# A change to a kernel

A Trainium2 kernel in raw Bass. Each change is traced through the code before it is run; then its result is given, and at the end why.

## The inputs

From the reference program:

~~~python
D_MODEL = 1024
BATCH = 1
SEQ = 2048
DEPTH = 1
DEC_BATCH = 8
DEC_SEQ = 16
PAST_LEN = 1024
CHUNK = 64
WINDOW = 128
WINDOW_CHUNKS = WINDOW // CHUNK
HEAD_DIM = 64
N_Q_HEADS = 8
N_KV_HEADS = 2
GROUP = N_Q_HEADS // N_KV_HEADS
ATTN_WIDTH = N_Q_HEADS * HEAD_DIM
KV_WIDTH = N_KV_HEADS * HEAD_DIM
CONV_CH = 512
CONV_K = 31
FFN_K = 3
D_FF = 2816
N_BUCKETS = 32
MAX_DISTANCE = 128
RMS_EPS = 1e-6
LN_EPS = 1e-5
NEG = -1e30
IN_SIZES = (ATTN_WIDTH, KV_WIDTH, KV_WIDTH, CONV_CH, CONV_CH, D_MODEL, D_MODEL)
IN_WIDTH = sum(IN_SIZES)
IN_SPLITS = tuple(int(s) for s in np.cumsum(IN_SIZES)[:-1])
kernel_name = "hybrid_swa_conformer_convffn_stream_step"
_drawn_inputs = setup_inputs
def setup_inputs(seed: int = 0) -> dict:
    key = jax.random.key(seed)
    ks = iter(jax.random.split(key, 40))
    f32 = jnp.float32
    def nrm(shape, scale):
        return jax.random.normal(next(ks), shape, f32) * scale
    def gain(shape):
        return 1.0 + nrm(shape, 0.05)
    L = DEPTH
    return {
        "x_prompt": nrm((BATCH, SEQ, D_MODEL), 1.0),
        "x_sample": nrm((DEC_BATCH, DEC_SEQ, D_MODEL), 1.0),
        "cache_k": nrm((L, DEC_BATCH, WINDOW, N_KV_HEADS, HEAD_DIM), 1.0),
        "cache_v": nrm((L, DEC_BATCH, WINDOW, N_KV_HEADS, HEAD_DIM), 1.0),
        "cache_conv": nrm((L, DEC_BATCH, CONV_K - 1, CONV_CH), 0.5),
        "cache_ffn": nrm((L, DEC_BATCH, FFN_K - 1, D_FF), 1.0),
        "c_prompt": nrm((BATCH, D_MODEL), 1.0),
        "c_sample": nrm((DEC_BATCH, D_MODEL), 1.0),
        "rel_table": nrm((N_BUCKETS, N_Q_HEADS), 0.5),
        "w_ada": nrm((L, D_MODEL, 6 * D_MODEL), 0.5 * D_MODEL ** -0.5),
        "b_ada": nrm((L, 6 * D_MODEL), 0.02),
        "g_pre_mix": gain((L, D_MODEL)),
        "g_post_mix": gain((L, D_MODEL)),
        "g_pre_ffn": gain((L, D_MODEL)),
        "g_post_ffn": gain((L, D_MODEL)),
        "w_in": nrm((L, D_MODEL, IN_WIDTH), D_MODEL ** -0.5),
        "sinks": nrm((L, N_Q_HEADS), 1.0),
        "w_o_attn": nrm((L, ATTN_WIDTH, D_MODEL), ATTN_WIDTH ** -0.5),
        "conv_w": nrm((L, CONV_K, CONV_CH), CONV_K ** -0.5),
        "conv_b": nrm((L, CONV_CH), 0.02),
        "ln_g": gain((L, CONV_CH)),
        "ln_b": nrm((L, CONV_CH), 0.02),
        "w_pw": nrm((L, CONV_CH, D_MODEL), CONV_CH ** -0.5),
        "w_out": nrm((L, D_MODEL, D_MODEL), D_MODEL ** -0.5),
        "w_gate": nrm((L, D_MODEL, D_FF), D_MODEL ** -0.5),
        "w_up": nrm((L, D_MODEL, D_FF), D_MODEL ** -0.5),
        "ffn_conv_w": nrm((L, FFN_K, D_FF), FFN_K ** -0.5),
        "ffn_conv_b": nrm((L, D_FF), 0.02),
        "w_down": nrm((L, D_FF, D_MODEL), D_FF ** -0.5),
    }
def setup_inputs(seed=0):
    import zlib
    import numpy as np
    out = dict(_drawn_inputs(seed))
    spreads = {}
    factors = {'g_post_mix': 3.793,
     'g_post_ffn': 4.095,
     'sinks': 8.0,
     'conv_b': 5.339,
     'ln_g': 3.453,
     'ln_b': 8.0,
     'ffn_conv_b': 8.0}
    for name, (base, spread) in spreads.items():
        noise = np.random.default_rng([zlib.crc32(name.encode()), seed]).standard_normal(out[name].shape)
        drawn = base * np.exp(spread * noise) if base else spread * noise
        out[name] = __import__('jax').numpy.asarray(drawn.astype(out[name].dtype))
    for name, factor in factors.items():
        out[name] = (out[name] * factor).astype(out[name].dtype)
    return out
~~~

## The kernel

This version passes the check below. Parts that the changes do not touch are left out, as marked.

~~~python
from contextlib import ExitStack, contextmanager
import numpy as np
import concourse.bass as bass
from concourse import mybir
ALU = mybir.AluOpType
ACT = mybir.ActivationFunctionType
AX = mybir.AxisListType
F32 = mybir.dt.float32
F16 = mybir.dt.float16
P = 128
D = 1024
KD = D // P
# ... lines 13 to 19 left out
SQ = 16
# ... lines 21 to 29 left out
BLOCK = (352, 352, 384)
# ... lines 31 to 36 left out
U_IN, U_MIX, U_OUT, U_UP, U_DOWN, UNITS = 0, 30, 38, 46, 90, 106
# ... lines 38 to 40 left out
def events(*kinds, chosen=lambda kind, g, b: True):
    order = [("pre", 0, 0)]
    for g in range(GROUPS):
        order += [("pre", g, 1)] + [(k, g, b) for k in ("mean", "var") for b in range(2)]
        order += [(k, g, b) for b in range(2) for k in ("post", "ffn")]
        if g + 1 < GROUPS:
            order.append(("pre", g + 1, 0))
        order += [("end", g, b) for b in range(2)]
    return {e: n + 1 for n, e in enumerate(e for e in order if e[0] in kinds and chosen(*e))}
def not_early(kind, g, b):
    return kind != "pre" or g == 0 or b == 1
SUM = events("pre", "mean", "var", "post", "ffn", "end")
ROOT = events("pre", "var", "post", "ffn", "end")
ACC = events("pre", "mean", "var", "post", "ffn", "end", chosen=not_early)
SQUARED = events("pre", "var", chosen=not_early)
# ... lines 56 to 59 left out
def pieces(g, b):
    lo, hi = b * BLOCK[g], (b + 1) * BLOCK[g]
    if SAMPLE[g] and b == 1:
        return [(lo, PROMPT[g] - lo, False), (PROMPT[g], SAMPLE[g], True)]
    return [(lo, hi - lo, False)]
def streaming_layer(nc, x, w8, w11, w_ada, b_ada, cond, gains, rel, onehot, headmask, identity, sinks, sinks_s,
# ... lines 66 to 68 left out
    with ExitStack() as ctx:
# ... lines 70 to 76 left out
        ps_score = bank("ps_score", [P, 2, 512])
# ... lines 78 to 103 left out
        scratch = [w.rearrange("p (k t) -> p k t", k=KD) for w in (yc_words[:, :], shared[:, 15360:18432])]
        squares_first = [xres_words[:, n * 3072:(n + 1) * 3072].rearrange("p (k t) -> p k t", k=KD) for n in range(2)]
        squares_later = shared[:, 12288:15360].rearrange("p (k t) -> p k t", k=KD)
# ... lines 107 to 116 left out
        newt, acc, acc_next = (small[:, n, :] for n in (0, 2, 4))
# ... lines 118 to 174 left out
        sq_ready = sem("sq_ready")
# ... lines 176 to 180 left out
        ss_acc = sem("ss_acc")
        ss_mm = sem("ss_mm")
# ... lines 183 to 190 left out
        x1_sq = sem("x1_sq")
        y_ready = sem("y_ready")
# ... lines 193 to 215 left out
        dve_own = sem("dve_own")
        dve_conv = sem("dve_conv")
        pool_own = sem("pool_own")
        act_own = sem("act_own")
        block = ctx.enter_context(nc.Block())
        class Own:
# ... lines 222 to 232 left out
            def loop(self, lo, hi, steps):
                at = self.n
                with self.eng.Fori(lo, hi) as i:
                    self.extra = (i - lo) * steps
# ... lines 237 to 239 left out
                self.n = at + steps * (hi - lo)
# ... lines 241 to 255 left out
        def store_y(sp, g, b):
            c0, c1 = b * BLOCK[g], (b + 1) * BLOCK[g]
# ... lines 258 to 271 left out
        def _(sp):
            for dst, src in firsts:
                sp.dma_start(dst, src).then_inc(first_in, 16)
            def load_x(g, b, again=False):
                c = slice(b * BLOCK[g], (b + 1) * BLOCK[g])
                src = x[:, :, START[g] + c.start:START[g] + c.stop]
                dst = xres[:, :, c] if again else scratch[b][:, :, 0:BLOCK[g]]
# ... lines 279 to 307 left out
            for g in range(GROUPS):
                if g > 0:
                    for s in range(2):
                        sp.wait_ge(w_lo, g * UNITS + s - 1)
# ... lines 312 to 314 left out
                    for b in range(2):
                        sp.wait_ge(y_ready, 2 * (g - 1) + b + 1)
                        store_y(sp, g - 1, b)
                def units8(lo, hi, late=False):
                    with sp.Fori(lo, hi) as i:
                        for s in range(2):
                            sp.wait_ge(w_lo, g * UNITS + 2 * i + s - 1)
                            unit8(2 * i + s, s)
                        if late:
                            late_units(i)
                for lo, hi in ((1, U_OUT // 2), (U_OUT // 2, U_DOWN // 2)):
                    if lo > 1:
                        sp.wait_ge(yc_ready, 2 * g + 2)
                        sp.wait_ge(att_ready, ITEM0[g + 1])
                        for b in range(2):
                            load_x(g, b, again=True)
                    if g == 0 and lo == 1:
                        units8(lo, LATE_PAIR + 1)
                        late_units(LATE_PAIR)
                        units8(LATE_PAIR + 1, LATE_PAIR + ADA_LATE // 4, True)
                        units8(LATE_PAIR + ADA_LATE // 4, hi)
                    elif g == 0:
                        units8(lo, U_UP // 2 + 1)
                        sp.wait_ge(mm, out_passes(0, 1, KD))
                        for n in range(2):
                            sp.dma_start(ada_last[:, 4 * n:4 * n + 4],
                                         w_ada[5 * KD + 4 * n:5 * KD + 4 * n + 4, :, :, :]
                                         .rearrange("u p k n -> p u k n")).then_inc(ada_in[n], 16)
                        units8(U_UP // 2 + 1, hi)
                    else:
                        units8(lo, hi)
                for lo, hi in ((0, 2), (2, KD)):
                    if lo > 0 and g < GROUPS - 1:
                        sp.wait_ge(gelu_ready, 2 * (g + 1) * FT)
                        load_x(g + 1, 0)
                    with sp.Fori(lo, hi) as i:
                        for s in range(2):
                            sp.wait_ge(w_lo, g * UNITS + U_DOWN + 2 * i + s - 1)
                            sp.dma_start(raw[:, s, :, :],
                                         w11[bass.ds(2 * i + s, 1), :, :, :].rearrange("u p k n -> p (u k) n"))\
                              .then_inc(w_in[s], 16)
            for b in range(2):
                sp.wait_ge(y_ready, 2 * (GROUPS - 1) + b + 1)
                store_y(sp, GROUPS - 1, b)
            last = PROMPT[2]
            for dst, src in ((kp, kk[:, CHUNK + last - 128:CHUNK + last]), (vp, vv[:, CHUNK + last - 128:CHUNK + last]),
                             (ffnp, ffn_tail[:, :, :]), (ffns, ffn_tail_s[:, :, :, :]),
                             (convp, glu[:, :, last:last + TAPS - 1]),
                             (k_new, ks[:, :, CHUNK:SKEYS]), (v_new, vw[:, :, CHUNK:SKEYS]),
                             (convs, glu_s[:, :, :, SQ:SQ + TAPS - 1]),
                             (k_old, cache_k), (v_old, cache_v)):
                sp.dma_start(dst, src).then_inc(stored, 16)
            sp.wait_ge(stored, 16 * OUTPUTS)
        @block.gpsimd
        def _(pool):
            def low(unit, s, nk, n=None):
# ... lines 371 to 395 stand in the diff
        @block.tensor
        def _(pe):
            def split_product(out, s, kw, nk, moving, k0, cols, start, stop, parts=None, at=None, aside=None):
                if parts is None:
                    parts = whl[:, s]
                for k in range(nk):
                    for wpart, xpart in ((0, 0), (0, 1), (1, 0)):
                        w = parts[:, wpart, kw + k, :] if len(parts.shape) == 4 else \
                            parts[:, :, wpart, kw + k, :].rearrange("p o c -> p (o c)")
                        ins = pe.matmul(out, w, moving[:, xpart, k0 + k, cols],
                                        start=start and k == 0 and wpart + xpart == 0,
                                        stop=stop and k == nk - 1 and wpart == 1)
                    if k == at:
                        aside()
                return ins
            def column_sums(g, kind, b):
                B = BLOCK[g]
                pe.wait_ge(ss_acc, ACC[kind, g, b])
                pe.matmul(ps_score[:, b, 0:B], ones[:, :], acc[:, b * B:(b + 1) * B], start=True, stop=True)\
                  .then_inc(ss_mm, 1)
            def token_sums(g, kind, b):
                B, Q = BLOCK[g], BLOCK[g] // 4
                if kind == "pre" and b == 0 and g > 0:
                    pe.wait_ge(next_sum, KD * g)
                    src = acc_next[:, 0:B]
                else:
                    pe.wait_ge(ss_acc, ACC[kind, g, b])
                    src = acc[:, b * B:(b + 1) * B]
                for c in range(4):
                    ins = pe.matmul(ps_score[0:Q, b, 384 + c:385 + c], src[:, Q * c:Q * c + Q], ones[:, 0:1],
                                    start=True, stop=True)
                ins.then_inc(ss_mm, 1)
            def spread(g, kind, b):
                Q = BLOCK[g] // 4
                pe.wait_ge(diag_ready, ROOT[kind, g, b])
                for c in range(4):
                    ins = pe.matmul(ps_score[:, b, Q * c:Q * c + Q], ones[0:Q, :], diag[0:Q, c, 0:Q],
                                    start=True, stop=True)
                ins.then_inc(rstd_ready, 1)
            def psum_free(g, tile, b, parity):
                if isinstance(tile, int) and g * TILES + tile < 2:
                    return
                pe.wait_ge(free[parity], read_done(g, tile - 2, parity, b))
            def plain(g, unit, tile, parity, b, at=None, aside=None):
                pe.wait_ge(w_lo, g * UNITS + unit + 1)
                psum_free(g, tile, b, parity)
                cols = slice(b * BLOCK[g], (b + 1) * BLOCK[g])
                split_product(main[:, 2 * parity + b, 0:BLOCK[g]], parity, 0, KD, hm, 0, cols,
                              True, True, at=at, aside=aside).then_inc(mm, 1)
            def item_operands(item):
                pe.wait_ge(staged, item + 1)
                if not isinstance(item, int) or item > 0:
                    pe.wait_ge(att_ready, item)
            def item_scores(g, n):
# ... lines 450 to 493 left out
            for n in range(ADA_PAIRS):
                if n == 2:
                    token_sums(0, "pre", 0)
                if n == 4:
                    spread(0, "pre", 0)
# ... lines 499 to 502 left out
                for k in range(KD):
                    ins = pe.matmul(out, silu_c[:, k, :], ada_raw[n % ADA_SLOTS][:, :, k, :],
                                    start=(k == 0), stop=(k == KD - 1))
                ins.then_inc(ada_mm, 1)
            pe.wait_ge(ada_copied, ADA_PAIRS)
            for u in range(2 * KD):
                ins = pe.transpose(ps_score[:, 1, NVEC * u:NVEC * u + NVEC], ada_rows[:, P * u:P * u + P],
                                   ident[0:NVEC, 0:NVEC])
            ins.then_inc(ada_turned, 1)
            pe.wait_ge(tables_in, 16 * len(tables))
            for w in range(0, P, 4):
                if w == P // 2:
                    token_sums(0, "pre", 1)
                for half in range(2):
                    ins = pe.matmul((ps_av, ps_pt)[w // 64][64 * half:64 * half + 64, 8 * (w % 64):8 * (w % 64) + 32],
                                    oh_sb[:, 127 - w:127 - w + CHUNK, 0], rel_sb, start=True, stop=True)
            ins.then_inc(bias_mm, 1)
            def sample_bias():
                pe.wait_ge(tables_done, 1)
                for w in range(0, SKEYS, 4):
                    ins = pe.matmul((ps_av, ps_pt)[w // 64][:, 8 * (w % 64):8 * (w % 64) + 32],
                                    oh_sb[:, 127 - w:127 - w + SQ, :].rearrange("p x r -> p (x r)"), rel_sb,
                                    start=True, stop=True)
                ins.then_inc(bias_mm, 1)
            def last_product(n):
                pe.wait_ge(ada_in[n // 4], 16 * (ada_before(n // 4) + ADA_LATE // 4 + 1))
                for k in range(KD):
                    ins = pe.matmul(ps_pt[:, NVEC * n:NVEC * n + NVEC], ada_last[:, n, k, :], silu_c[:, k, :],
                                    start=(k == 0), stop=(k == KD - 1))
                if n == KD - 1:
                    ins.then_inc(ada_mm, 1)
            def late_product(i, half, s):
                pe.wait_ge(ada_in[s], 16 * (i - LATE_PAIR + 1 + ada_before(s)))
                at = 256 + NVEC * (4 * (i - LATE_PAIR - 4 * half) + s)
                for k in range(KD):
                    ins = pe.matmul(ps_score[:, half, bass.ds(at, NVEC)],
                                    ada_late[s][:, k, :], silu_c[:, k, :], start=(k == 0), stop=(k == KD - 1))
                ins.then_inc(ada_mm, 1)
            PROMPT_ITEM = (item_scores, item_transpose, item_output)
            def pair(g, n, kinds=None, late=None):
                def between(part, slots):
                    if kinds:
                        kinds[part](g, n - 5)
                    if late is not None:
                        for s in slots:
                            late_product(n, late, s)
                plain(g, 2 * n, 2 * n, 0, 0)
                between(0, ())
                plain(g, 2 * n, 2 * n, 0, 1)
                plain(g, 2 * n + 1, 2 * n + 1, 1, 0)
                between(1, (0, 1))
                plain(g, 2 * n + 1, 2 * n + 1, 1, 1)
                between(2, (2, 3))
# ... lines 556 to 561 stand in the diff
                for unit in range(2):
                    plain(g, unit, unit, unit, 0)
                pe.wait_ge(h_ready, 4 * g + 2)
                for unit in range(2):
                    plain(g, unit, unit, unit, 1)
                if g == 0:
                    sample_bias()
                late = 0 if g == 0 else None
                with pe.Fori(1, 5) as i:
                    pair(g, i, late=late)
                if g == 0:
                    pe.wait_ge(tables_done, 2)
                    with pe.Fori(5, 7) as i:
                        pair(g, i, PROMPT_ITEM, late=1)
                with pe.Fori(7 if g == 0 else 5, 12) as i:
                    pair(g, i, PROMPT_ITEM)
                plain(g, 24, 24, 0, 0)
                item_scores(g, 7)
                plain(g, 24, 24, 0, 1)
                plain(g, 25, 25, 1, 0)
                item_transpose(g, 7)
                for b in range(2):
                    column_sums(g, "mean", b)
                plain(g, 25, 25, 1, 1)
                item_output(g, 7)
                plain(g, 26, 26, 0, 0)
                item_scores(g, 8)
                plain(g, 26, 26, 0, 1)
                item_transpose(g, 8)
                plain(g, 27, 27, 1, 0)
                item_output(g, 8)
                item_scores(g, 9)
                plain(g, 27, 27, 1, 1)
                item_transpose(g, 9)
                item_output(g, 9)
                for b in range(2):
                    token_sums(g, "var", b)
                plain(g, 28, 28, 0, 0)
                for b in range(2):
                    spread(g, "var", b)
                plain(g, 28, 28, 0, 1)
                pe.wait_ge(ln_ready, 2 * g + 2)
                (item_scores if g < GROUPS - 1 else sample_scores)(g, 10)
                plain(g, 29, 29, 1, 0)
                (item_transpose if g < GROUPS - 1 else sample_transpose)(g, 10)
                plain(g, 29, 29, 1, 1)
                (item_output if g < GROUPS - 1 else sample_output)(g, 10)
                if g == GROUPS - 1:
                    sample_scores(g, 11)
                    sample_transpose(g, 11)
                    sample_output(g, 11)
                def mix(m, s):
                    pe.wait_ge(w_lo, g * UNITS + U_MIX + m + 1)
                    for half, src in ((0, att), (1, yc)):
                        if half == 1:
                            pe.wait_ge(yc_ready, 2 * g + 2)
                        for b in range(2):
                            psum_free(g, T_MIX + 2 * m + half, b, half)
                            split_product(main[:, 2 * half + b, 0:B], s, 4 * half, 4, src, 0,
                                          slice(b * B, (b + 1) * B), True, True).then_inc(mm, 1)
# ... lines 622 to 625 left out
                def out_pass(b, n, s, slot, first):
                    pe.wait_ge(free[s], g * TILES + T_OUT + KD // 2 * b + first)
                    split_product(main[:, 2 * s + b, 0:B], s, 0, KD, hm, 0, slice(b * B, (b + 1) * B), True, True,
                                  w_out_parts[:, slot]).then_inc(mm, 1)
                pe.wait_ge(mg_lo, g * 2 * KD + 2 * KD - 1)
                for n in range(2):
                    pe.wait_ge(w_lo, g * UNITS + U_OUT + n + 1)
                    out_pass(0, n, n, w_out_slot(n), 0)
                with pe.Fori(1, 4) as i:
                    for s in range(2):
                        pe.wait_ge(w_lo, g * UNITS + U_OUT + 2 * i + s + 1)
# ... lines 637 to 662 left out
                def down_half(m, parity, s):
                    pe.wait_ge(f_lo, 2 * (g * FT + KMAX * (s + 1)))
                    pe.wait_ge(w_lo, g * UNITS + U_DOWN + 2 * m + s + 1)
                    for b in range(2):
# ... lines 667 to 669 left out
                        split_product(main[:, 2 * parity + b, 0:B], s, 0, KMAX, f, KMAX * s,
                                      slice(b * B, (b + 1) * B), s == 0, s == 1,
                                      at=5 if final else None,
                                      aside=lambda: token_sums(g, "end", 0)).then_inc(mm, 1)
# ... lines 674 to 678 left out
                if g < GROUPS - 1:
                    token_sums(g + 1, "pre", 0)
                down_half(6, 0, 1)
                down_half(7, 1, 0)
                if g < GROUPS - 1:
                    spread(g + 1, "pre", 0)
                down_half(7, 1, 1)
                spread(g, "end", 0)
                token_sums(g, "end", 1)
                spread(g, "end", 1)
        @block.scalar
        def _(act):
            own = Own(act, act_own)
            def high(g, unit, s, nk, steps, n=None):
                act.wait_ge(w_in[s], 8 * (g * UNITS + unit - s) + 16)
                if steps is not None:
                    act.wait_ge(mm, steps)
                dst = whl[:, s, 0, 0:nk, :] if n is None else w_out_parts[:, w_out_slot(n), 0]
                act.activation(dst, raw[:, s, 0:nk, :], ACT.Copy, scale=WSCALE)
                act.activation(raw[:, s, 0:nk, :], raw[:, s, 0:nk, :], ACT.Copy, scale=WSCALE).then_inc(w_hi, 1)
            def tile_read(g, step, b):
                act.wait_ge(mm, steps_done(g, step, b))
            def blk(g, b):
                return slice(b * BLOCK[g], (b + 1) * BLOCK[g])
            def square(src, dst):
                act.activation(dst, src, ACT.Square).then_inc(sq_ready, 1)
            def sqrt_of(g, kind, b):
                n, Q = ROOT[kind, g, b], BLOCK[g] // 4
                act.wait_ge(var_ready, n)
                act.activation(stat[0:Q, 1, :], stat[0:Q, 0, :], ACT.Sqrt).then_inc(root_ready, 1)
            def high_of_h(g, b, index, steps):
                for k in steps:
                    act.wait_ge(xa_ready, apply_base(g, index) + k + 1)
                    c0, w, _ = pieces(g, b)[-1 if k == KD else 0]
                    at = c0 - b * BLOCK[g]
                    if k == KD:
                        ins = act.activation(hm[:, 0, :, c0:c0 + w], scratch[b][:, :, at:at + w], ACT.Copy)
                    else:
                        ins = act.activation(hm[:, 0, k, c0:c0 + w], scratch[b][:, k, 0:w], ACT.Identity,
# ... lines 718 to 753 left out
            def glu_tanh(g, step, b):
# ... lines 755 to 759 left out
                act.activation(small[:, 0, blk(g, b)], main[:, b, 0:BLOCK[g]], ACT.Tanh, scale=0.5 * UNSCALE)\
                   .then_inc(free[0], 1)
            def gate_tanh(g, step, parity, b):
                tile_read(g, step, b)
                act.activation(gates[:, bass.ds(step - 14, 1), blk(g, b)].rearrange("p o t -> p (o t)"),
                               main[:, 2 * parity + b, 0:BLOCK[g]], ACT.Tanh, scale=0.5 * UNSCALE)\
# ... lines 766 to 768 left out
            def kv_tile(g, step, parity, b):
# ... lines 770 to 773 left out
                for c0, w, sample in pieces(g, b):
                    at = c0 - b * BLOCK[g]
# ... lines 776 to 800 left out
            def read_out(g, step, parity, b, dst, scale):
                tile_read(g, step, b)
                return act.activation(dst, main[:, 2 * parity + b, 0:BLOCK[g]], ACT.Copy, scale=scale)
            for g in range(GROUPS):
                B = BLOCK[g]
                if g == 0:
                    def first_squares(b):
                        act.wait_ge(x_in[b], 16)
                        square(scratch[b][:, :, 0:B], squares_first[b][:, :, 0:B])
                    first_squares(0)
                    for n in range(ADA_PAIRS):
                        if n == 2:
                            sqrt_of(g, "pre", 0)
# ... lines 814 to 820 left out
                    sqrt_of(g, "pre", 1)
                else:
                    act.wait_ge(x_in[1], 16 * (2 * g + 1))
                    square(scratch[1][:, :, 0:B], squares_later[:, :, 0:B])
                    act.wait_ge(y_ready, 2 * g)
                    high_of_h(g, 0, 0, range(0, 6))
                    sqrt_of(g, "pre", 1)
# ... lines 828 to 901 left out
                def out_read(b, n):
                    act.wait_ge(mm, out_passes(g, b, n + 1))
                    act.activation(scratch[b][:, n, 0:B], main[:, 2 * (n % 2) + b, 0:B], ACT.Square, scale=UNSCALE)\
                       .then_inc(out_sq, 1)
                    act.activation(mixed[:, n, blk(g, b)], main[:, 2 * (n % 2) + b, 0:B], ACT.Copy, scale=UNSCALE)\
                       .then_inc(free[n % 2], 1)
                def x1_squares(b, tiles):
                    for k in tiles:
                        act.wait_ge(x1_step, KD * (2 * g + b) + k + 1)
                        act.activation(scratch[b][:, k, 0:B], xres[:, k, blk(g, b)], ACT.Square).then_inc(x1_sq, 1)
# ... lines 912 to 937 left out
                def mlp(i, first=False):
                    if not first:
# ... lines 940 to 946 left out
                    for b in range(2):
                        if first:
# ... lines 949 to 951 left out
                        for c0, w, sample in pieces(g, b):
                            src = main[:, b, c0 - b * B:c0 - b * B + w]
# ... lines 954 to 986 left out
                def down(m, parity, last=False, first=False, nxt=False):
# ... lines 988 to 998 left out
                    if nxt:
                        for j in range(2):
                            act.activation(small[:, 3, 384 * j:384 * j + BLOCK[g + 1]],
                                           scratch[0][:, bass.ds(2 * (m - 2) + j, 1), 0:BLOCK[g + 1]]
                                           .rearrange("p o t -> p (o t)"), ACT.Square).then_inc(next_sq, 1)
                    for b in range(2):
                        if not first:
                            act.wait_ge(down_sum, 14 * g + 2 * m + b - 3)
                        tile_read(g, S_DOWN + 2 * m + 1, b)
                        act.activation(small[:, parity, blk(g, b)], main[:, 2 * parity + b, 0:B], ACT.Square,
                                       scale=UNSCALE).then_inc(down_sq, 1)
                        act.activation(fo[:, bass.ds(m, 1), blk(g, b)].rearrange("p o t -> p (o t)"),
                                       main[:, 2 * parity + b, 0:B], ACT.Copy, scale=UNSCALE)\
                           .then_inc(free[parity], 1)
                        if last and b == 0:
                            sqrt_of(g, "end", 0)
                for m in range(2):
                    down(m, m, first=True)
# ... lines 1017 to 1024 left out
                if g < GROUPS - 1:
                    sqrt_of(g + 1, "pre", 0)
                down(7, 1, last=True)
                sqrt_of(g, "end", 1)
# ... lines 1029 to 1031 left out
        def _(dve):
            own = Own(dve, dve_own)
            def blk(g, b):
                return slice(b * BLOCK[g], (b + 1) * BLOCK[g])
# ... lines 1036 to 1042 left out
            own.link(dve.scalar_tensor_tensor(out=silu_c[:, :, :], in0=tanh_c, scalar=1.0, in1=cond_sb,
                                              op0=ALU.add, op1=ALU.mult))
# ... lines 1045 to 1055 left out
            def sample_table():
# ... lines 1057 to 1062 left out
                dve.tensor_reduce(bias_s[:, :], bias_prod, AX.X, ALU.add).then_inc(tables_done, 1)
            def coefficients(products, part0):
# ... lines 1065 to 1067 left out
                own.link(dve.tensor_tensor(modf, products.rearrange("p (a n) -> p a n", n=NVEC),
                                           bada_sb[:, m0:m0 + n].unsqueeze(2).broadcast_to([P, n, NVEC]), ALU.add))
                for part, gain, plus in ((1, 0, 1.0), (2, 1, 0.0), (4, 2, 1.0), (5, 3, 0.0)):
                    if part0 <= part < part0 + n // KD:
                        own.mark(dve.scalar_tensor_tensor(
                            out=mod[:, part, :, :], in0=mod[:, part, :, :], scalar=plus,
                            in1=gain_sb[:, gain, :].unsqueeze(2).broadcast_to([P, KD, NVEC]), op0=ALU.add,
                            op1=ALU.mult))
                own.wait()
            def feature_sum(dst, src):
                return dve.tensor_reduce(dst, src.rearrange("p k t -> p t k"), AX.X, ALU.add)
            def mean_square(g, kind, b, scale, eps):
                Q = BLOCK[g] // 4
                dve.wait_ge(ss_mm, SUM[kind, g, b])
                dve.tensor_scalar(stat[0:Q, 0, :], ps_score[0:Q, b, 384:388], scale, eps, ALU.mult, ALU.add)\
                   .then_inc(var_ready, 1)
            def reciprocal_root(g, kind, b, scale, eps, begun=False):
                Q = BLOCK[g] // 4
# ... lines 1086 to 1092 left out
                own.link(dve.tensor_scalar(t, t, -0.5, 1.5, ALU.mult, ALU.add))
# ... lines 1094 to 1098 left out
            def rstd(g, kind, b):
                dve.wait_ge(rstd_ready, ROOT[kind, g, b])
                return ps_score[:, b, 0:BLOCK[g]]
            def over_tiles(a, n):
                return a.unsqueeze(1).broadcast_to([P, n, a.shape[1]])
            def square_sum(g, kind, b, src):
                dve.wait_ge(sq_ready, SQUARED[kind, g, b])
                feature_sum(acc[:, blk(g, b)], src).then_inc(ss_acc, 1)
            def per_stream(coef):
                return coef[:, :, 1:NVEC].unsqueeze(3).broadcast_to([P, KD, STREAMS, SQ])
            def scaled(g, b, index, src, r, k):
                scale = 3 * (index // 2) + 1
                if k < KD:
                    c0, w, _ = pieces(g, b)[0]
                    dve.scalar_tensor_tensor(out=scratch[b][:, k, 0:w], in0=src[:, k, 0:w],
# ... lines 1114 to 1117 left out
                at = c0 - b * BLOCK[g]
                own.link(dve.tensor_tensor(scratch[b][:, :, at:at + w], src[:, :, at:at + w],
                                           over_tiles(r[:, at:at + w], KD), ALU.mult))
                v = scratch[b][:, :, at:at + w].rearrange("p k (s t) -> p k s t", t=SQ)
# ... lines 1122 to 1124 left out
                for k in range(KD):
                    ins = dve.tensor_tensor(v[:, k], v[:, k], per_stream(mod[:, scale - 1])[:, k], ALU.add)
                ins.then_inc(xa_ready, 1)
            def low_of_h(g, b, index, k):
                dve.wait_ge(h_hi, apply_base(g, index) + k + 1)
                c0, w, _ = pieces(g, b)[-1 if k == KD else 0]
                at = c0 - b * BLOCK[g]
                if k < KD:
                    ins = dve.scalar_tensor_tensor(out=hm[:, 1, k, c0:c0 + w], in0=scratch[b][:, k, 0:w],
                                                   scalar=mod[:, 3 * (index // 2), k, 0:1],
                                                   in1=hm[:, 0, k, c0:c0 + w], op0=ALU.add, op1=ALU.subtract)
                else:
                    ins = dve.tensor_tensor(hm[:, 1, :, c0:c0 + w], scratch[b][:, :, at:at + w],
# ... lines 1138 to 1147 left out
            def residual(g, b, part, src, r, ready, each, squares=False):
                for c0, w, sample in pieces(g, b)[1:]:
                    at = c0 - b * BLOCK[g]
# ... lines 1151 to 1156 left out
                    dve.tensor_tensor(xres[:, :, c0:c0 + w], src[:, :, c0:c0 + w], xres[:, :, c0:c0 + w], ALU.add)
# ... lines 1158 to 1162 left out
                def add_squares(k):
                    dve.wait_ge(x1_sq, KD * (2 * g + b) + k + 1)
                    if k == 0:
                        own.mark(dve.tensor_copy(acc[:, blk(g, b)], scratch[b][:, 0, 0:BLOCK[g]]))
                        return
                    own.wait()
                    ins = dve.tensor_tensor(acc[:, blk(g, b)], acc[:, blk(g, b)], scratch[b][:, k, 0:BLOCK[g]],
                                            ALU.add)
                    if k < KD - 1:
                        own.mark(ins)
                    else:
                        ins.then_inc(ss_acc, 1)
                product(0)
                for k in range(KD):
# ... lines 1177 to 1179 left out
                    ins = dve.tensor_tensor(xres[:, k, c0:c0 + w], src[:, k, c0:c0 + w], xres[:, k, c0:c0 + w],
                                            ALU.add)
                    if each or k == KD - 1:
                        ins.then_inc(ready, 1)
# ... lines 1184 to 1188 left out
            def logits(g, n, first_chunk=False):
                dve.wait_ge(scores, ITEM0[g] + n + 1)
                for j in range(2):
                    own.mark(dve.tensor_tensor(prob[:, 256 * j:256 * j + 256], ps_score[:, j, 0:256],
                                               bias[:, 2 * j:2 * j + 2, :].rearrange("p i w -> p (i w)"), ALU.add))
# ... lines 1194 to 1197 left out
            def sample_logits(g, n):
                dve.wait_ge(scores, ITEM0[g] + n + 1)
                own.link(dve.tensor_tensor(prob[:, 0:4 * SKEYS].rearrange("p (s w) -> p s w", s=4),
                                           ps_score[:, 0, 0:4 * SKEYS].rearrange("p (s w) -> p s w", s=4),
                                           over_tiles(bias_s[:, :], 4), ALU.add))
# ... lines 1203 to 1213 left out
            def normalise(g, n, keys):
                dve.wait_ge(exped, ITEM0[g] + n + 1)
                own.link(dve.tensor_reduce(rowsum[:, :], rows(keys), AX.X, ALU.add))
                own.link(dve.tensor_tensor(rowsum[:, :], rowsum[:, :], esink[:, :], ALU.add))
# ... lines 1218 to 1225 left out
            def sample_out(g, n):
# ... lines 1227 to 1229 left out
                hi, lo = (att[:, part, :, c0:c0 + 4 * SQ].rearrange("p m (s t) -> p m s t", s=4) for part in (0, 1))
                for m in range(4):
                    own.mark(dve.tensor_copy(hi[:, m], src[:, m]))
                own.wait()
                for m in range(4):
                    ins = dve.tensor_tensor(lo[:, m], src[:, m], hi[:, m], ALU.subtract)
                ins.then_inc(att_ready, 1)
            def glu_pass(c):
                return 2 * c if c < 2 else 6 + 2 * c
            def glu_tile(g, c, b):
                step = glu_pass(c)
                th = small[:, 0, blk(g, b)]
                dve.wait_ge(free[0], read_done(g, step, 0, b))
                own.link(dve.tensor_scalar(th, th, 0.5 * UNSCALE, 0.5 * UNSCALE, ALU.mult, ALU.add))
                dve.wait_ge(mm, steps_done(g, step + 1, b))
                for c0, w, sample in pieces(g, b):
                    at = c0 - b * BLOCK[g]
                    value, gate = main[:, 2 + b, at:at + w], small[:, 0, c0:c0 + w]
                    if sample:
                        out = glu_s[:, bass.ds(c, 1), :, TAPS - 1:TAPS - 1 + SQ].rearrange("p o s t -> p (o s) t")
                        value, gate = (a.rearrange("p (s t) -> p s t", t=SQ) for a in (value, gate))
                    else:
                        out = glu[:, bass.ds(c, 1), TAPS - 1 + c0:TAPS - 1 + c0 + w].rearrange("p o t -> p (o t)")
                    ins = dve.tensor_tensor(out, value, gate, ALU.mult)
                ins.then_inc(free[1], 1)
            def conv_parts(g):
                if SAMPLE[g]:
                    return [(0, 320, False), (320, 320, False), (PROMPT[g], SAMPLE[g], True)]
                return [(0, 352, False), (352, 352, False)]
            def conv_taps(g, c, taps, count):
                parts = conv_parts(g)
                for j in taps:
                    for n, (c0, w, sample) in enumerate(parts):
                        if sample:
                            src = glu_s[:, bass.ds(c, 1), :, j:j + SQ].rearrange("p o s t -> p (o s) t")
                            out = dw[:, bass.ds(c, 1), c0:c0 + w].rearrange("p o (s t) -> p (o s) t", t=SQ)
                        else:
                            src = glu[:, bass.ds(c, 1), c0 + j:c0 + j + w].rearrange("p o t -> p (o t)")
                            out = dw[:, bass.ds(c, 1), c0:c0 + w].rearrange("p o t -> p (o t)")
                        tap = convw_sb[:, bass.ds(c, 1), j:j + 1].rearrange("p o t -> p (o t)")
                        if j == 0:
                            ins = dve.tensor_scalar(out, src, tap, convb_sb[:, bass.ds(c, 1)], ALU.mult, ALU.add)
                        else:
                            dve.wait_ge(dve_conv, count + len(parts) * (j - 1) + n + 1)
                            ins = dve.scalar_tensor_tensor(out=out, in0=src, scalar=tap, in1=out,
                                                           op0=ALU.mult, op1=ALU.add)
                        ins.then_inc(dve_conv, 1)
            conv_done = [0]
            for g in range(GROUPS):
                B = BLOCK[g]
                if g == 0:
                    square_sum(g, "pre", 0, squares_first[0][:, :, 0:B])
                    reciprocal_root(g, "pre", 0, 1.0 / D, RMS_EPS)
                    dve.wait_ge(consts_in, CONSTS)
                    dve.wait_ge(ada_turned, 1)
                    coefficients(ps_score[:, 1, 0:2 * KD * NVEC], 0)
                    modulated(g, 0, 0, scratch[0], rstd(g, "pre", 0))
# ... lines 1287 to 1293 stand in the diff
                        low_of_h(g, 0, 0, k)
                    reciprocal_root(g, "pre", 1, 1.0 / D, RMS_EPS, begun=True)
                modulated(g, 1, 1, scratch[1], rstd(g, "pre", 1))
                if g == 0:
                    prompt_tables()
                if g > 0:
                    dve.wait_ge(stored, 16 * 2 * g)
                if SAMPLE[g]:
                    dve.memset(qz, 0.0).then_inc(qz_cleared, 1)
                if g > 0:
                    own.link(dve.tensor_copy(glu[:, :, 0:TAPS - 1],
                                             glu[:, :, PROMPT[g - 1]:PROMPT[g - 1] + TAPS - 1]))
                for b in range(2):
                    glu_tile(g, 0, b)
                if g == 0:
                    sample_table()
                per_tile = TAPS * len(conv_parts(g))
                def taps(c, lo, hi):
                    conv_taps(g, c, range(lo, hi), conv_done[0] + c * per_tile)
                def glu_whole(c):
                    dve.wait_ge(free[1], read_done(g, glu_pass(c) + 1, 1, 1))
                glu_whole(0)
                taps(0, 0, 11)
                for b in range(2):
                    glu_tile(g, 1, b)
                taps(0, 11, TAPS)
                glu_whole(1)
                taps(1, 0, 19)
                def item_pair(item, c, lo, hi, glu_c=None):
                    logits(g, item, g + item == 0)
                    mid = lo + 2
                    taps(c, lo, mid)
                    normalise(g, item, P)
                    if glu_c is not None:
                        glu_tile(g, glu_c, 0)
                    taps(c, mid, hi)
                    attention_out(g, item)
                    if glu_c is not None:
                        glu_tile(g, glu_c, 1)
                item_pair(0, 1, 19, TAPS, 2)
                glu_whole(2)
                item_pair(1, 2, 0, 11, 3)
                item_pair(2, 2, 11, 21)
                item_pair(3, 2, 21, TAPS)
                glu_whole(3)
                item_pair(4, 3, 0, 11)
                item_pair(5, 3, 11, 21)
                item_pair(6, 3, 21, TAPS)
                conv_done[0] += CT * per_tile
                logits(g, 7)
                if g == 0:
                    dve.wait_ge(ada_mm, ADA_PAIRS + ADA_LATE)
                    coefficients(ps_score[:, 0, 256:256 + 2 * KD * NVEC], 2)
                    coefficients(ps_score[:, 1, 256:256 + KD * NVEC], 4)
                dve.wait_ge(dve_conv, conv_done[0])
                for b in range(2):
                    feature_sum(acc[:, blk(g, b)], dw[:, :, blk(g, b)]).then_inc(ss_acc, 1)
                normalise(g, 7, P)
                for b in range(2):
                    dve.wait_ge(ss_mm, SUM["mean", g, b])
                    own.link(dve.tensor_scalar(newt[:, blk(g, b)], ps_score[:, b, 0:B], 1.0 / (CT * P), None,
# ... lines 1355 to 1360 left out
                for b in range(2):
                    square_sum(g, "var", b, ln_work[:, :, blk(g, b)])
# ... lines 1363 to 1371 left out
                def swish(b):
                    dve.wait_ge(silu_ready, 2 * g + b + 1)
                    dve.scalar_tensor_tensor(out=dw[:, :, blk(g, b)], in0=ln_work[:, :, blk(g, b)], scalar=1.0,
                                             in1=dw[:, :, blk(g, b)], op0=ALU.add, op1=ALU.mult)\
# ... lines 1376 to 1395 left out
                with own.loop(0, KD, 2) as m:
                    for b in range(2):
                        c = blk(g, b)
                        dve.wait_ge(mm, steps_done(g, S_MIX + 2 * m, b))
                        dve.scalar_tensor_tensor(out=small[:, 0, c],
                                                 in0=gates[:, bass.ds(m, 1), c].rearrange("p o t -> p (o t)"),
                                                 scalar=1.0, in1=main[:, b, 0:B], op0=ALU.add, op1=ALU.mult)\
                           .then_inc(free[0], 1)
                    for b in range(2):
                        c = blk(g, b)
                        dve.wait_ge(mm, steps_done(g, S_MIX + 2 * m + 1, b))
                        dve.scalar_tensor_tensor(out=small[:, 1, c],
                                                 in0=gates[:, bass.ds(KD + m, 1), c].rearrange("p o t -> p (o t)"),
                                                 scalar=1.0, in1=main[:, 2 + b, 0:B], op0=ALU.add, op1=ALU.mult)\
# ... lines 1410 to 1412 left out
                        dve.tensor_tensor(small[:, 2, c], small[:, 0, c], small[:, 1, c], ALU.add)\
# ... lines 1414 to 1422 left out
                for b in range(2):
                    def add_out(k):
                        dve.wait_ge(out_sq, KD * (2 * g + b) + k + 1)
                        ins = dve.tensor_tensor(acc[:, blk(g, b)], acc[:, blk(g, b)], scratch[b][:, k, 0:B], ALU.add)
                        if k < KD - 1:
                            own.link(ins)
                        else:
                            ins.then_inc(ss_acc, 1)
                    if b == 0:
                        dve.wait_ge(out_sq, KD * (2 * g + b) + 1)
                        own.link(dve.tensor_copy(acc[:, blk(g, b)], scratch[b][:, 0, 0:B]))
                        for k in range(1, KD):
                            add_out(k)
                    else:
                        dve.wait_ge(out_sq, KD * (2 * g + b) + 6)
                        own.link(feature_sum(acc[:, blk(g, b)], scratch[b][:, 0:6, 0:B]))
# ... lines 1439 to 1448 left out
                with own.loop(0, FT, 4 if not SAMPLE[g] else 6) as i:
                    for b in range(2):
                        dve.wait_ge(free[0], g * TILES + T_UP + 2 * i + b + 1)
                        parts = pieces(g, b)
                        for j in range(FTAPS):
                            tap = fw_sb[:, bass.ds(i, 1), j:j + 1].rearrange("p o t -> p (o t)")
                            for c0, w, sample in parts:
# ... lines 1456 to 1461 left out
                                if j == 0:
                                    ins = dve.tensor_scalar(out, src, tap, fb_sb[:, bass.ds(i, 1)], ALU.mult, ALU.add)
                                else:
                                    ins = dve.scalar_tensor_tensor(out=out, in0=src, scalar=tap, in1=out,
                                                                   op0=ALU.mult, op1=ALU.add)
# ... lines 1467 to 1471 left out
                    for b in range(2):
# ... lines 1473 to 1475 left out
                        dve.scalar_tensor_tensor(out=small[:, 2, c], in0=main[:, 2 + b, 0:B], scalar=UNSCALE,
# ... lines 1477 to 1487 left out
                own.link(dve.memset(acc[:, 0:2 * B], 0.0))
                if g < GROUPS - 1:
                    own.link(dve.memset(acc_next[:, 0:BLOCK[g + 1]], 0.0))
                def down_squares(m, parity, nxt=False, blocks=(0, 1)):
                    if nxt:
                        for j in range(2):
# ... lines 1494 to 1497 left out
                            a = acc_next[:, 0:BLOCK[g + 1]]
                            dve.tensor_tensor(a, a, small[:, 3, 384 * j:384 * j + BLOCK[g + 1]], ALU.add)\
                               .then_inc(next_sum, 1)
                    for b in blocks:
# ... lines 1502 to 1504 left out
                        a = acc[:, blk(g, b)]
                        dve.tensor_tensor(a, a, small[:, parity, blk(g, b)], ALU.add)\
                           .then_inc(ss_acc if isinstance(m, int) and m == KD - 1 else down_sum, 1)
# ... lines 1508 to 1516 left out
                if g < GROUPS - 1:
                    reciprocal_root(g + 1, "pre", 0, 1.0 / D, RMS_EPS)
                    r = rstd(g + 1, "pre", 0)
                    for k in range(KD):
                        scaled(g + 1, 0, 0, scratch[0], r, k)
                down_squares(7, 1, blocks=(0,))
                reciprocal_root(g, "end", 0, 1.0 / D, RMS_EPS)
                down_squares(7, 1, blocks=(1,))
                for b in range(2):
                    for p in range(2):
                        dve.wait_ge(free[p], (g + 1) * TILES - (1 if b == 0 and p == 1 else 0))
                    residual(g, b, 5, fo, rstd(g, "end", b), y_ready, False)
                    if b == 0:
                        reciprocal_root(g, "end", 1, 1.0 / D, RMS_EPS)
# ... lines 1531 to 1623 left out
~~~

## The check

Each version is built for the chip and then run in the instruction-level simulator with its race detector on. The run must end, and the outputs must be finite and agree with the reference within bounds. A version can fail by a data race, a semaphore race, a deadlock, NaN or inf, wrong values, a read of memory that it has not written, or a refusal by the build. The simulator fills memory that was never written with NaN and refuses most reads of bytes that still belong to an earlier tile.

## Change 1, to the kernel above

~~~diff
--- before.py
+++ after.py
@@ -371,25 +371,34 @@
                 pool.wait_ge(w_hi, unit + 1)
                 parts = whl[:, s, :, 0:nk, :] if n is None else w_out_parts[:, w_out_slot(n)]
                 nc.gpsimd.tensor_tensor(parts[:, 1], raw[:, s, 0:nk, :], parts[:, 0], ALU.subtract).then_inc(w_lo, 1)
+            def sum_tiles(src, ready, own):
+                total = acc[:, BLOCK[g]:2 * BLOCK[g]]
+                for k in range(1, KD):
+                    ready(k)
+                    if k > 1:
+                        pool.wait_ge(pool_own, own + k - 1)
+                    nc.gpsimd.tensor_tensor(total, total if k > 1 else src[:, 0, 0:BLOCK[g]],
+                                            src[:, k, 0:BLOCK[g]], ALU.add)\
+                      .then_inc(pool_own if k < KD - 1 else ss_acc, 1)
+                return own + KD - 2
+            own = 0
             for g in range(GROUPS):
                 for lo, hi, nk in ((0, U_OUT // 2, KD), (U_UP // 2, U_DOWN // 2, KD),
                                    (U_DOWN // 2, UNITS // 2, KMAX)):
+                    if lo == 0 and g > 0:
+                        for s in range(2):
+                            low(g * UNITS + s, s, nk)
+                        lo = 1
+                        pool.wait_ge(ss_mm, SUM["end", g - 1, 1])
+                        pool.wait_ge(sq_ready, SQUARED["pre", g, 1])
+                        own = sum_tiles(squares_later, lambda k: None, own)
                     if lo == U_UP // 2:
                         for n in range(KD):
                             low(g * UNITS + U_OUT + n, n % 2, KD, n)
                         for s in range(2):
                             low(g * UNITS + lo * 2 + s, s, nk)
                         lo += 1
-                        total = acc[:, BLOCK[g]:2 * BLOCK[g]]
-                        for k in range(1, KD):
-                            pool.wait_ge(x1_sq, KD * (2 * g + 1) + k + 1)
-                            first = total
-                            if k == 1:
-                                first = scratch[1][:, 0, 0:BLOCK[g]]
-                            else:
-                                pool.wait_ge(pool_own, (KD - 2) * g + k - 1)
-                            nc.gpsimd.tensor_tensor(total, first, scratch[1][:, k, 0:BLOCK[g]], ALU.add)\
-                              .then_inc(pool_own if k < KD - 1 else ss_acc, 1)
+                        own = sum_tiles(scratch[1], lambda k: pool.wait_ge(x1_sq, KD * (2 * g + 1) + k + 1), own)
                     with pool.Fori(lo, hi) as i:
                         for s in range(2):
                             low(g * UNITS + 2 * i + s, s, nk)
@@ -556,6 +565,7 @@
             for g in range(GROUPS):
                 B = BLOCK[g]
                 if g > 0:
+                    pe.wait_ge(y_ready, 2 * g)
                     token_sums(g, "pre", 1)
                 spread(g, "pre", 1)
                 pe.wait_ge(h_ready, 4 * g + 1)
@@ -1287,7 +1297,6 @@
                     square_sum(g, "pre", 1, squares_first[1][:, :, 0:B])
                     reciprocal_root(g, "pre", 1, 1.0 / D, RMS_EPS)
                 else:
-                    square_sum(g, "pre", 1, squares_later[:, :, 0:B])
                     for k in range(KD):
                         if k == 3:
                             mean_square(g, "pre", 1, 1.0 / D, RMS_EPS)
~~~

### Trace

1. Hunks in order.
 - Pool, new `sum_tiles(src, ready, own)`: writes `acc[:, B:2B]`, reads a source of eight tiles, and increments `pool_own` six times and `ss_acc` once.
 - Pool, `own = 0`, and a new block for `lo == 0 and g > 0`: two `low` calls, `lo = 1`, waits on `ss_mm` and `sq_ready`, then a sum over `squares_later`.
 - Pool, the old sum over `scratch[1]` is folded into `sum_tiles`, with its `x1_sq` wait passed as a lambda.
 - PE, `pe.wait_ge(y_ready, 2 * g)` before `token_sums(g, "pre", 1)`.
 - DVE, `square_sum(g, "pre", 1, squares_later...)` is removed, and with it a wait on `sq_ready`, a write of `acc` and one `ss_acc` increment.

2. Counts of `pool_own`. KD = 8, so k runs 1..7. k = 1 adds tile 0 and tile 1 with no own wait. k = 2 waits own+1, a middle trip k = 4 waits own+3, and k = 7 waits own+6 and increments `ss_acc`. Increments go to `pool_own` at k = 1..6, six in all, and the return is `own + 6`. With g = 0 there is one call, 0 to 6. With g = 1 the early call runs 6 to 12 and the late one 12 to 18. With g = 2 they run 18 to 24 and 24 to 30. Each wait names exactly the preceding add. The old base `(KD - 2) * g` would be wrong with two calls per group, but it is gone. The lambda is called at once, so its `g` is current.

3. Weight units. In the early block `low(g * UNITS + s, s, 8)` does units 0 and 1, then `pool.Fori(1, 19)` does units 2 to 37. For g = 0, `lo` remains 0. No unit is skipped or doubled, and `w_lo` still rises in unit order.

4. `ss_acc` values. The order of `ACC` for g = 0 is pre0 = 1, pre1 = 2, mean 3 and 4, var 5 and 6, post0 7, ffn0 8, post1 9, ffn1 10, end 11 and 12. `("pre", 1, 0)` is filtered out by `not_early`, so `("pre", 1, 1)` is 13. Can Pool's increment to 13 satisfy a wait for 11 or 12? Pool first runs `pool.wait_ge(ss_mm, SUM["end", g - 1, 1])`. That count is raised by PE's `token_sums(g, "end", 1)`, behind its own wait for 12. `SUM` places `("pre", 1, 0)` before the two ends, and PE issues it there, so the count names the right matmuls. Can DVE's mean increment (14) come before 13? DVE passes `mean_square(g, "pre", 1)` first, whose `ss_mm` wait needs PE to have taken 13. Both orders hold.

5. `acc` bytes. For g = 1 Pool writes columns 352:704; for g = 2 it writes 384:768. The earlier tenants are DVE's end sums in 0:704 and PE's reads of them. PE took each end half behind `ss_acc`, and `ss_mm` for `("end", g-1, 1)` follows both halves, since matmuls complete in program order as the Trainium skill's TensorE page states. Pool's wait therefore covers the DVE writes and the PE reads. The next writer is DVE's mean sum, after `mean_square(g, "pre", 1)`, hence after PE read Pool's total. Row 2 of `small` holds two blocks of 384, so 768 is within it.

6. `squares_later`. ACT writes it in `square(scratch[1]..., squares_later...)`, which increments `sq_ready`. `SQUARED` gives pre0 1, pre1 2, var 3 and 4, pre(1,1) 5; Pool waits for 5 in group 1 and reads only columns 0:B, those just written. Later users of `shared` were formerly behind a DVE read. Now the chain is Pool `ss_acc`, PE, `ss_mm`, DVE `mean_square` at k == 3. Before that DVE runs `low_of_h` for k = 0, 1, 2, which writes `hm`, and ACT runs `high_of_h`, which also writes `hm`. Neither printed write touches `shared[:, 12288:15360]`. ACT itself stops at `sqrt_of(g, "pre", 1)` until `var_ready`.

7. The wait DVE lost. DVE later overwrites `scratch[1]` in `modulated(g, 1, 1, scratch[1], ...)`, while ACT's square reads it. That write follows `rstd(g, "pre", 1)`, which follows the spread, the root, `ss_mm`, Pool's total and Pool's `sq_ready` wait. The protection is carried through.

8. PSUM bank of `ps_score[:, 1]`. `token_sums(g, "pre", 1)` writes columns 384:388 of the bank from which `residual(g - 1, 1, 5, fo, rstd(...))` reads columns 0:352. The Trainium skill's PSUM page says that two engines on one bank and quadrant collide even at disjoint columns. Formerly `ss_acc` came from DVE after that residual; Pool's increment says nothing about it. The new `pe.wait_ge(y_ready, 2 * g)` does: with `each` False every residual increments once, at k == 7, so value 2 in group 1 means the second block's last add finished. That add uses the last product, which used the rstd bank. Does the k = 7 add wait for its product? Its waits are in lines 1177 to 1179, left out; the passing code's stores rest on that same increment. DVE is in order besides, and the earlier `mean_square` reads precede it. The collision is closed by this line.

9. Can PE hang there? `y_ready` for group g-1 needs `rstd_ready` of end 0 and 1, from PE spreads issued before the new wait, and `free[...]` from ACT's down reads, which precede `sqrt_of(g, "end", 1)`. Neither depends on PE's later work.

10. Can Pool hang? Its early block first needs `w_hi` for units g*106 and g*106+1. Downstream of its sum stand PE's sums, DVE's `mean_square` and ACT's `sqrt_of(g, "pre", 1)`. If ACT issued those two `high` calls after that `sqrt_of`, a cycle would exist: ACT on DVE, DVE on PE, PE on Pool, Pool on ACT. The printed start of a later group on ACT has no `high` between `x_in` and `sqrt_of`. The calls therefore stand either near the end of the previous group (988 to 998, in the body of `down`, 1017 to 1024 or 1029 to 1030) or at 828 onward; these places are left out. What is printed on SP is that the next group's first slots are refilled as soon as `w_lo` reaches g*UNITS + s - 1, ahead of the y stores. For g = 1, s = 1 that is 106, every unit of group 0 lowered, and it does not need Pool's new sum. The loads are thus available early. No printed line places the high calls after the root, so no cycle is established, but this remains the main uncertainty.

11. Other waits of the early block. `ss_mm` for end 1 is reached without Pool beyond group g-1's weights. `sq_ready` needs ACT's `x_in[1]`, a load whose lines 312 to 314 are left out; the square itself precedes ACT's `y_ready` wait. SP's following `units8(1, ...)` needs `w_lo` of g*106 + 1, given by the first early `low`, so weights keep flowing during the sum.

12. Operand legality. Pool's operands `acc` and `squares_later` are slices of `small` and `shared`, the same kind as the old sum's `acc` and `scratch[1]`, the latter also a slice of `shared`. No PSUM operand reaches GpSimd. Both inputs are `[P, B]`. Values change at most by summation order.

13. Weighing. The riskiest new access is PE's write to bank 1 beside DVE's residual read, closed by `pe.wait_ge(y_ready, 2 * g)`. The shared `acc` and `ss_acc` are closed by `pool.wait_ge(ss_mm, SUM["end", g - 1, 1])`. The remaining risk is a hang through the unseen place of two `high` calls. The forecast is that the version passes.

Verdict before the run: it passes the check (chance of passing: 75 in 100).

### Result

The version passed the check.

## Why change 1 passed

A near version failed with a data race:

~~~text
PsumBankConflict: PSUM bank conflict (core 0): PE WRITE(ps_score) and the earlier DVE READ(ps_score) both use PSUM bank 5, partitions 0-31, and nothing orders them: the earlier instruction is DVE instruction #993 and engine PE is only synchronized with DVE instructions through #979.
[cut]
~~~

From that version to this one:

~~~diff
--- before.py
+++ after.py
@@ -566,4 +566,5 @@
                 B = BLOCK[g]
                 if g > 0:
+                    pe.wait_ge(y_ready, 2 * g)
                     token_sums(g, "pre", 1)
                 spread(g, "pre", 1)
~~~

The easiest place to break was PSUM. In the old order DVE itself raised `ss_acc` for `("pre", g, 1)` through `square_sum`, issued after the previous group's last `residual`. PE's `pe.wait_ge(ss_acc, ACC[kind, g, b])` therefore also placed PE after DVE's reads of `ps_score[:, 1, 0:B]` through `rstd(g, "end", b)`.

With the sum on Pool, that increment follows `pool.wait_ge(ss_mm, SUM["end", g - 1, 1])`. This covers the `acc` columns but not the residual's read of `ps_score`. `pe.wait_ge(y_ready, 2 * g)` restores the order, because the residual raises `y_ready` once per block on its last add.

The near version differs only by lacking that line. Its message names a PE write of `ps_score` in bank 5 against DVE read #993, with PE synchronized only through #979. The printed order points to `token_sums(g, "pre", 1)` against the residual's read of the root: the `spread` after it waits for `diag_ready`, and the root it spreads starts from DVE's `mean_square`, which DVE issues after that residual.

The rule, from the message and the Trainium skill's PSUM page, is that two engines' accesses to one bank and quadrant must be ordered. The page makes disjoint columns no excuse. Whether this version is clean on a chip is not run.

The trace in hindsight. Step 8 decided it: it saw that Pool's `ss_acc` "says nothing about" the residual's read and closed the bank with the `y_ready` wait, as the near run confirms. Recounted: `pool_own` ends at 6, 18 and 30 after the three groups, `ACC["pre", 1, 1]` is 13, `SQUARED["pre", 1, 1]` is 5. Step 10 rested on left-out lines for where ACT issues the two `high` calls; the passed run settles that no such cycle arises in the simulator. Step 8 also left open whether the k = 7 add waits for its product; the clean run is consistent with that, without showing the line. Step 11 left the `x_in[1]` load unseen, and the run ended.

To carry over. When a sum moves from one engine to another, list every earlier access that the old engine's increment also ordered, PSUM reads in the same bank included, and find the wait that now covers each.
